# A change to a kernel

A Trainium2 kernel in raw Bass. Each change is traced through the code before it is run; then its result is given, and at the end why.

## The inputs

From the reference program:

~~~python
D_MODEL = 1024
BATCH = 1
SEQ = 512
DEPTH = 1
N_META = 16
BLOCK_Q = 128
EPS = 1e-6
NEG_INF = -1e30
SSM_WIDTH = D_MODEL // 2
SSM_GROUP = 16
SSM_GROUPS = SSM_WIDTH // SSM_GROUP
SSM_STATE = 64
DT_MIN = 1e-3
DT_MAX = 1e-1
ATT_HEADS = 4
QK_DIM = 64
V_DIM = 2 * QK_DIM
ATT_WIDTH = ATT_HEADS * V_DIM
QK_COLS = ATT_HEADS * 2 * QK_DIM
IN_COLS = SSM_WIDTH + 2 * QK_COLS + ATT_WIDTH + 2 * D_MODEL
SPLITS = (SSM_WIDTH,
          SSM_WIDTH + QK_COLS,
          SSM_WIDTH + 2 * QK_COLS,
          SSM_WIDTH + 2 * QK_COLS + ATT_WIDTH,
          SSM_WIDTH + 2 * QK_COLS + ATT_WIDTH + D_MODEL)
D_FF = ((8 * D_MODEL // 3 + 127) // 128) * 128
CONV_W = 3
DEPTH_2 = 2
GLA_HEADS = 4
GLA_DK = D_MODEL // 2 // GLA_HEADS
GLA_DV = D_MODEL // GLA_HEADS
GLA_GATE_RANK = 16
GLA_TAU = 16.0
GLA_CHUNK = 64
NSA_HEADS = 16
NSA_GROUPS = 4
NSA_HPG = NSA_HEADS // NSA_GROUPS
NSA_HEAD_DIM = D_MODEL // NSA_HEADS
CMP_BLOCK = 32
CMP_STRIDE = 16
CMP_HIDDEN = 256
SLC_BLOCK = 64
def setup_inputs(seed=0):
    out = dict(first_inputs(seed))
    for name, value in second_inputs(seed + 1).items():
        if name != "x":
            out[name + "_2"] = value
    return out
def setup_inputs(seed=0):
    import zlib
    import numpy as np
    out = dict(_drawn_inputs(seed))
    spreads = {}
    factors = {'ssm_a_re': 200.0,
     'ssm_glu_b': 8.0,
     'conv_b': 3.193,
     'gla_norm_g_2': 3.464,
     'nsa_cmp_pe_2': 3.792,
     'ssm_a_im': 10.739,
     'ssm_log_dt': 2.73,
     'ssm_b_re': 11.721,
     'ssm_b_im': 19.061,
     'ssm_c_re': 11.363,
     'ssm_c_im': 14.065}
    for name, (base, spread) in spreads.items():
        noise = np.random.default_rng([zlib.crc32(name.encode()), seed]).standard_normal(out[name].shape)
        drawn = base * np.exp(spread * noise) if base else spread * noise
        out[name] = __import__('jax').numpy.asarray(drawn.astype(out[name].dtype))
    for name, factor in factors.items():
        out[name] = (out[name] * factor).astype(out[name].dtype)
    return out
~~~

## The kernel

This version passes the check below. Parts that the changes do not touch are left out, as marked.

~~~python
from contextlib import ExitStack, contextmanager
import itertools
import math
import numpy as np
import concourse.bass as bass
from concourse import mybir
F32 = mybir.dt.float32
I32 = mybir.dt.int32
U32 = mybir.dt.uint32
F32R = mybir.dt.float32r
ALU = mybir.AluOpType
ACT = mybir.ActivationFunctionType
AX = mybir.AxisListType
P = 128
D = 1024
KD = D // P
SEQ = 512
# ... lines 18 to 20 left out
TT = SEQ // P
# ... lines 22 to 31 left out
GH = 4
# ... lines 33 to 36 left out
ALPHA = 4 ** 0.25
# ... lines 38 to 43 left out
FFN_LINE = 160
NX = SEQ // P - 1
SPLITS = 5
# ... lines 47 to 147 left out
class Split:
    def __init__(self, W, nc, homes, slabs, sizes, hi_done, lo_done, free_by):
        self.W, self.nc, self.homes, self.slabs, self.sizes = W, nc, homes, slabs, sizes
        self.hi_done, self.lo_done, self.free_by = hi_done, lo_done, free_by
    @staticmethod
    def in_turn(ws, n, read_by):
        slots = ws.shape[1]
        return [ws[:, q % slots] for q in range(n)], [None] * min(n, slots) + read_by[0:max(n - slots, 0)]
# ... lines 156 to 162 left out
    def lo(self, dve, q):
        dve.wait_ge(self.hi_done, q + 1)
        self.nc.vector.tensor_tensor(self.part(q, 1), self.W.slot(self.slabs[q])[:, 0:self.sizes[q]],
                                     self.homes[q][:, 0, 0:self.sizes[q]], ALU.subtract).then_inc(self.lo_done, 1)
        self.W.retired_by(self.slabs[q], self.lo_done, q + 1)
    def both(self, pe, q, view):
        pe.wait_ge(self.lo_done, q + 1)
        return [view(self.part(q, y)) for y in range(2)]
THREE = ((0, 0), (0, 1), (1, 0))
def slab_view(k, w):
    return lambda s: s[:, 0:k * w].rearrange("p (k w) -> p k w", k=k)
# ... lines 174 to 189 left out
class Program:
    def __init__(self, nc, A, places1, places2, root):
        self.nc, self.A, self.p1, self.p2, self.root, self.stage_sems = nc, A, places1, places2, root, []
        self.offset = {}
        self.ps = root.enter_context(nc.psum_tensor("ps", [P, 8, 512], F32))
        self.ring = self.sb(root, "ring", [P, RING, 2048])
        self.ident = self.sb(root, "ident", [P, P])
        self.h = self.sb(root, "h", [P, TT + 1, D])
        self.x_slots = nc.dram_tensor("x_slots", (NB * P, D), F32).ap()
        self.g_slots = nc.dram_tensor("g_slots", (NB * P, EG), F32).ap()
        self.s5_u = nc.dram_tensor("s5_u", (4, P, C8, NB8), F32).ap()
        self.s5_k = nc.dram_tensor("s5_k", (4, P, 240), F32).ap()
        self.s5_y = nc.dram_tensor("s5_y", (4, P, C8, NB8), F32).ap()
        self.y_slots = nc.dram_tensor("y_slots", (NB * P, D), F32).ap()
# ... lines 204 to 209 stand in the diff
        self.W.held = self.n_moe[0][NGRP * EG][0]
    @contextmanager
    def new_stage(self):
# ... lines 213 to 233 left out
    def over(self, name, shape, under, skip=0, dt=F32):
        return self.nc.alloc_sbuf_tensor_at(name, shape, dt, offset=self.offset[under] + skip)
# ... lines 236 to 296 left out
    def fm_product3(self, w, col, x, out, done, m=P):
# ... lines 298 to 302 left out
        return ins.then_inc(done, 1)
    def tm_product3(self, pe, S, q0, n, x, read, done, bank_free):
        for i in range(n):
            w = S.both(pe, q0 + i, slab_view(2, D))
            for kk in range(2):
                k = 2 * i + kk
                for t in range(TT):
                    if k == 0:
                        bank_free(t)
                    for a, b in THREE:
                        for hf in range(2):
                            ins = self.nc.tensor.matmul(self.ps[:, 2 * t + hf, :], x[a][:, k, P * t:P * (t + 1)].bitcast(F32R),
                                                        w[b][:, kk, hf * 512:hf * 512 + 512],
                                                        start=(k == 0 and a == b), stop=(k == 2 * n - 1 and a == 1))
                    if k == 2 * n - 1:
# ... lines 318 to 323 stand in the diff
            normed, turned, evac, lo_out, own = self.sems(tag, "normed", "turned", "evac", "lo_out", "own")
            def bank(t, hf):
# ... lines 326 to 334 left out
            def _(dve):
                def lo_part(t):
                    for hf in range(2):
                        q, c = slice(4 * hf, 4 * hf + 4), slice(P * t, P * (t + 1))
# ... lines 339 to 345 stand in the diff
                    nc.vector.scalar_tensor_tensor(h[:, t, :], h[:, t, :], st[:, 2, t:t + 1], bet, ALU.mult, ALU.add).then_inc(normed, 1)
                    if dstT is not None and t:
# ... lines 348 to 351 left out
            def _(pe):
                for t in range(TT if dstT is not None else 0):
                    pe.wait_ge(normed, t + 1)
# ... lines 355 to 359 left out
            def _(sp):
                W.send(sp)
                if to_dram is not None:
                    for t in range(TT):
                        sp.wait_ge(normed, t + 1)
                        sp.dma_start(to_dram[t * P:(t + 1) * P, :], h[:, t, :]).then_inc(self.out_stored, 16)
                    sp.wait_ge(self.out_stored, 16 * TT)
    def residual(self, link, t, new, centred, scale=ALPHA):
        st, y = self.lst, self.h[:, t, :].rearrange("p (a c) -> p a c", a=2)
        link(self.nc.vector.scalar_tensor_tensor(y, y, scale, new, ALU.mult, ALU.add, accum_out=st[:, 3, t:t + 1]))
        self.nc.vector.tensor_scalar(st[:, 4, t:t + 1], st[:, 3, t:t + 1], -1 / D, None, ALU.mult).then_inc(centred, 1)
    def squares(self, act, junk, centred):
        for t in range(TT):
            act.wait_ge(centred, t + 1)
            if t:
                act.wait_ge(self.squared, TT * (self.n_ln - 1) + t)
# ... lines 376 to 384 stand in the diff
    def centre_first(self, dve, link, gam):
        dve.wait_ge(self.ln_in, 32 * self.n_ln)
        for t in range(2):
            dve.wait_ge(self.squared, TT * (self.n_ln - 1) + t + 1)
            self.centre(dve, link, gam, t)
    def front_stage(self, m):
        nc, ps, W, A, h = self.nc, self.ps, self.W, self.A, self.h
        with self.new_stage() as ctx:
# ... lines 393 to 398 left out
            y, junk, g1 = ar[:, 0:2048].rearrange("p (a c) -> p a c", a=2), ar[:, 2048:3072], ar[:, 3072:4096]
# ... lines 400 to 593 left out
            def _(act):
# ... lines 595 to 618 left out
                for what, i in moves:
# ... lines 620 to 633 left out
                    elif what == "p":
# ... lines 635 to 637 left out
                        else:
# ... lines 639 to 643 left out
                            nc.scalar.activation(qkT[:, i - 4].rearrange("p (a c) -> p a c", a=2), src, ACT.Copy,
                                                 scale=gc[:, (i - 4) // 4:(i - 4) // 4 + 1]).then_inc(proj_out, 1)
# ... lines 646 to 962 left out
    def attend_stage(self, m):
        nc, ps, W = self.nc, self.ps, self.W
# ... lines 965 to 967 left out
        N = len(units)
# ... lines 969 to 973 left out
        with self.new_stage() as ctx:
# ... lines 975 to 980 left out
            m_done, s_done, s_read, maxed, exped, w_done, t_done, t_out, o_done, o_out, own = self.sems(
# ... lines 982 to 986 left out
            def _(pe):
                def attention(it):
# ... lines 989 to 1007 left out
                    if 0 <= u < N:
                        hd, i = units[u]
                        nq, nk, q0 = shape[i]
# ... lines 1011 to 1020 left out
                    if u >= 0:
                        hd, i = units[u]
                        nq, nk, q0 = shape[i]
# ... lines 1024 to 1032 left out
                for it in range(turns):
                    pieces, total, n_pass, n_step = attention(it), sum(0 <= u < N for u in (it, it - 2, it - 3)), 0, 0
                    passes = 24 * len(halves[it])
# ... lines 1036 to 1055 left out
            def _(act):
                for it in range(turns):
                    if it < N:
                        nq, nk, q0 = shape[units[it][1]]
                        act.wait_ge(maxed, it + 1)
                        for j in range(2):
                            x = s[0:nq, it % 3, j, 0:nk]
                            nc.scalar.activation(x, x, ACT.Exp, bias=st[0:nq, it % 3, j:j + 1],
                                                 accum_out=st[0:nq, it % 3, 2 + j:3 + j]).then_inc(exped, 1)
# ... lines 1065 to 1082 left out
            def _(dve):
# ... lines 1084 to 1086 left out
                for it in range(N + 4):
                    u = it - 4
                    if u >= 0:
                        hd, i = units[u]
                        nq, nk, q0 = shape[i]
                        dve.wait_ge(o_done, u + 1)
                        V.tensor_copy(oT[:, hd, q0:q0 + nq], ps[:, 5, 0:nq]).then_inc(o_out, 1)
                    if it < N:
                        hd, i = units[it]
                        nq, nk, q0 = shape[i]
# ... lines 1097 to 1109 left out
                    if 0 <= u < N:
                        nq, nk, q0 = shape[units[u][1]]
# ... lines 1112 to 1137 left out
    def mix_stage(self, m):
        nc, ps, W, A, h = self.nc, self.ps, self.W, self.A, self.h
        with self.new_stage() as ctx:
# ... lines 1141 to 1146 left out
            mean128, gb, sub, loads, loaded = m["mean128"], m["gb"], m["sub"], m["mx_loads"], m["mx_loaded"]
# ... lines 1148 to 1315 left out
            def _(act):
# ... lines 1317 to 1324 left out
                for i in range(4):
# ... lines 1326 to 1328 left out
                    nc.scalar.activation(sg[:, i % 2].rearrange("p (a c) -> p a c", a=2), pair(at["u", i]), ACT.Sigmoid,
                                         bias=gb[:, i:i + 1]).then_inc(u_out, 1)
# ... lines 1331 to 1527 left out
    def first_block(self, x):
        A, sb = self.A, self.sb
        with ExitStack() as at:
# ... lines 1531 to 1534 left out
            ws = self.sb_line(at, "mx_ws", [P, 2, 2, 2048], FFN_LINE)
# ... lines 1536 to 1539 left out
            read = [(m["proj_done"], f["p", 2 * i + 1] + 1) for i in range(6)] + [(m["proj_done"], f["t", 5 * j + 4] + 1) for j in range(2)]
            read += [(m["gate_done"], 4 * q + 4) for q in range(8)] + [(m["pr_done"], turn["u", 3] + 1)]
            read += [(m["pr_done"], turn[z, i] + 1) for z in "sa" for i in (3, 7)]
            homes, free_by = Split.in_turn(ws, 21, read)
# ... lines 1544 to 1560 left out
    def gla_project(self, m):
        nc, ps, W, A, h = self.nc, self.ps, self.W, self.A, self.h
        with self.new_stage() as ctx:
            sb = self.sb
            x, qd, kn, kt, rT, oT = (m["xh"], m["xl"]), m["qd"], m["kn"], m["kt"], m["r"], m["o"]
            v, oh, ol = m["v"], m["oh"], m["ol"]
# ... lines 1567 to 1577 left out
            ws = self.sb_line(ctx, "gp_ws", [P, 2, 2, 2048], 0)
            sq = kt[:, 2:4]
            loaded, start, qk_done, qk_out, low_done, low_out, z_done, z_out, e_done, cs_done, eb_done, dd_done, et_done, \
                v_read, v_done, v_out, r_done, r_out, hi_done, lo_done, e_free, own, actown, kt_done, kt_out, s_done, s_out, kv_done, st_done, \
                o_done, o_out, sq_done, sq_sum, mean_done, mean_out, rs, o_ready, oh_done, ol_done, go_read, y_done, y_out = self.sems(
                    "gp", "loaded", "start", "qk_done", "qk_out", "low_done", "low_out", "z_done", "z_out", "e_done",
                    "cs_done", "eb_done", "dd_done", "et_done", "v_read", "v_done", "v_out", "r_done", "r_out",
                    "hi_done", "lo_done", "e_free", "own", "act_own", "kt_done", "kt_out", "s_done", "s_out", "kv_done", "st_done",
                    "o_done", "o_out", "sq_done", "sq_sum", "mean_done", "mean_out", "rs", "o_ready", "oh_done", "ol_done", "go_read", "y_done", "y_out")
            loads = [(wup, A["gla_w_gate_up_2"][0]), (bg[:], A["gla_b_gate_2"].rearrange("o (t p) -> p (o t)", p=P)),
                     (restart, self.const(2, "restart")), (mask, self.const(2, "glamask")),
# ... lines 1589 to 1594 stand in the diff
            units = [(hd, p) for hd in range(GH) for p in range(4)]
            N = len(units)
            turns = range(-2, N + 3)
            passes = {it: range(192 * n // len(turns), 192 * (n + 1) // len(turns)) for n, it in enumerate(turns)}
            tiles_of = {it: [j for j in range(8) if it in passes and 24 * j + 23 in passes[it]] for it in range(-2, N + 6)}
            ybank = (0, 4, 6, 2)
            centred, zeroed = self.sems("gl", "centred", "zeroed")
            self.zeros_in = self.sem("zeros_in")
            self.n_ln += 1
            block = ctx.enter_context(nc.Block())
            def rows(n):
                return slice(64 * (n % 2), 64 * (n % 2) + 64)
# ... lines 1607 to 1609 left out
            def _(pe):
# ... lines 1611 to 1620 left out
                self.tm_product3(pe, S, 5, 4, x, v_read, v_done, lambda t: pe.wait_ge(qk_out, (5, 7, 8, 8)[t]))
                def groups(it):
# ... lines 1623 to 1630 left out
                    if 0 <= it < N:
                        hd, p = units[it]
                        if it == 0:
                            pe.wait_ge(kt_out, GH)
# ... lines 1635 to 1646 left out
                    if 1 <= it <= N:
# ... lines 1648 to 1652 left out
                        else:
                            pe.wait_ge(o_out, it - 1)
# ... lines 1655 to 1665 left out
                    if hd is not None:
                        pe.wait_ge(sq_sum, hd + 1)
                        if hd:
                            pe.wait_ge(mean_out, hd)
                        nc.tensor.matmul(ps[:, 3, :], mean, sq[:, 0], start=True, stop=True).then_inc(mean_done, 1)
                        yield
                for it in turns:
                    todo, total = groups(it), (it < 0) + (0 <= it < N) + (1 <= it <= N) + (head_of(it) is not None)
                    n_step = 0
                    for n_pass, x_pass in enumerate(passes[it]):
                        j, k = divmod(x_pass, 24)
                        if k == 0:
                            w = S.both(pe, 9 + j // 2, slab_view(KD, 256))
                            if j >= 2:
                                pe.wait_ge(r_out, j - 1)
                            else:
                                pe.wait_ge(v_out, 1)
                        a, b = THREE[k % 3]
# ... lines 1684 to 1686 left out
                        if k == KD - 1 and a == 1:
                            ins.then_inc(r_done, 1)
                        if n_step * len(passes[it]) <= total * n_pass and n_step < total:
                            next(todo)
# ... lines 1691 to 1721 stand in the diff
                S.hi(act, 1)
                act.wait_ge(low_done, 1)
                nc.scalar.copy(glow, ps[0:16, 0, :]).then_inc(low_out, 1)
# ... lines 1725 to 1731 left out
                for hd in range(GH):
                    act.wait_ge(z_out, hd + 1)
                    link(nc.scalar.activation(e[:, hd], e[:, hd], ACT.Exp, scale=-1.0))
                    nc.scalar.activation(e[:, hd], e[:, hd], ACT.Ln, bias=one[:]).then_inc(e_done, 1)
# ... lines 1736 to 1739 left out
                for hd in range(GH):
                    act.wait_ge(cs_done, hd + 1)
                    nc.scalar.activation(e[:, hd], X[:, hd], ACT.Exp, scale=1 / 16).then_inc(eb_done, 1)
                    act.wait_ge(dd_done, hd + 1)
                    nc.scalar.activation(kn[:, hd], X[:, hd], ACT.Exp, scale=-1 / 16).then_inc(eb_done, 1)
                    nc.scalar.activation(mn[:, hd], mn[:, hd], ACT.Exp, scale=-1 / 16).then_inc(et_done, 1)
# ... lines 1746 to 1756 left out
                for it in range(-2, N + 5):
# ... lines 1758 to 1761 left out
                    if 1 <= it <= N:
                        hd, p = units[it - 1]
                        act.wait_ge(o_done, it)
                        nc.scalar.copy(oT[:, 2 * hd:2 * hd + 2, P * p:P * p + P].rearrange("p a (n c) -> p n a c", n=2),
                                       ps[:, 6:8, 0:128].rearrange("p n (a c) -> p n a c", a=2)).then_inc(o_out, 1)
                        if p == 3:
                            act.wait_ge(o_out, it)
                            if hd:
                                act.wait_ge(rs, hd)
                            nc.scalar.activation(sq, oT[:, 2 * hd:2 * hd + 2], ACT.Square).then_inc(sq_done, 1)
                    for j in tiles_of[it]:
                        act.wait_ge(r_done, j + 1)
                        nc.scalar.activation(rT[:, j], ps[:, j % 2, :], ACT.Silu).then_inc(r_out, 1)
# ... lines 1775 to 1777 left out
                    if hd is not None:
# ... lines 1779 to 1782 left out
                        nc.scalar.activation(rr, ps[:, 3, :], ACT.Ln, bias=eps[:]).then_inc(mean_out, 1)
                        act.wait_ge(mean_out, hd + 1)
                        nc.scalar.activation(rr, rr, ACT.Exp, scale=-0.5).then_inc(rs, 1)
                    hd = head_of(it - 2)
                    if hd is not None:
                        for a in range(2):
                            act.wait_ge(o_ready, 2 * hd + a + 1)
                            nc.scalar.copy(oh[:, GH * a + hd].bitcast(F32R), oT[:, 2 * hd + a]).then_inc(oh_done, 1)
                for q in range(15, 17):
# ... lines 1792 to 1798 stand in the diff
                V = nc.vector
                V.memset(one[:], 1.0).then_inc(start, 1)
                V.memset(eps[:], LN_EPS).then_inc(start, 1)
# ... lines 1802 to 1806 left out
                for hd in range(GH):
# ... lines 1808 to 1812 left out
                for hd in range(GH):
                    dve.wait_ge(e_done, hd + 1)
                    dve.wait_ge(z_out, GH)
# ... lines 1816 to 1841 left out
                for it in range(N + 6):
                    if it < N:
                        hd, p = units[it]
                        dve.wait_ge(s_done, it + 1)
                        if it >= 2:
                            dve.wait_ge(o_done, it - 1)
                        V.copy_predicated(Sm[:, it % 2, :], mask.bitcast(U32), ps[:, 2, 0:64]).then_inc(s_out, 1)
                        for n in (2 * p, 2 * p + 1):
                            dve.wait_ge(kv_done, 2 * it + n % 2 + 1)
                            new = state[:, (n + 1) % 4]
                            if n == 0:
                                if it:
                                    dve.wait_ge(st_done, 2 * it)
                                V.tensor_copy(new, ps[:, 4, 0:256]).then_inc(st_done, 1)
                            else:
                                dve.wait_ge(st_done, 2 * it + n % 2)
                                if n % 2 and it:
                                    dve.wait_ge(o_done, it)
                                V.scalar_tensor_tensor(new, state[:, n % 4], m["dec"][:, hd, n:n + 1], ps[:, 4 + n % 2, 0:256],
                                                       ALU.mult, ALU.add).then_inc(st_done, 1)
# ... lines 1862 to 1868 left out
                    if hd is not None:
                        dve.wait_ge(rs, hd + 1)
                        for a in range(2):
                            y = oT[:, 2 * hd + a]
                            link(V.scalar_tensor_tensor(y, y, gn[:, a:a + 1], rr, ALU.mult, ALU.mult))
                            dve.wait_ge(r_out, 2 * hd + a + 1)
                            V.tensor_tensor(y, y, rT[:, 2 * hd + a], ALU.mult).then_inc(o_ready, 1)
                    hd = head_of(it - 3)
                    if hd is not None:
                        for a in range(2):
                            dve.wait_ge(oh_done, 2 * hd + a + 1)
                            V.tensor_tensor(ol[:, 2 * hd + a].bitcast(F32R), oT[:, 2 * hd + a], oh[:, GH * a + hd], ALU.subtract).then_inc(ol_done, 1)
                for q in range(15, 17):
# ... lines 1882 to 1891 stand in the diff
                    pool.dma_start(to, frm).then_inc(loaded, 16)
                pool.wait_ge(st_done, 2 * N)
                for to, frm in m["ln_loads"]:
                    pool.dma_start(to, frm).then_inc(self.ln_in, 16)
                pool.wait_ge(o_done, N)
                zero = m["xT"][:, 2:4].rearrange("p a c -> p (a c)")
                nc.gpsimd.memset(m["xT"][:, 2:6], 0.0).then_inc(zeroed, 1)
# ... lines 1899 to 1901 left out
                pool.dma_start(self.y_slots[P * (NB - 2):P * NB, :].rearrange("(b p) d -> p b d", p=P),
                               m["xT"][:, 2:6].rearrange("p (b a) c -> p b (a c)", b=2)).then_inc(self.zeros_in, 16)
# ... lines 1904 to 1908 left out
    def moe_stage(self, tag, units, next_held, xT, yb, first, ln_loads):
        nc, ps, W, A, h = self.nc, self.ps, self.W, self.A, self.h
        with self.new_stage() as ctx:
# ... lines 1912 to 1917 left out
            gs, eq, over = (sb(ctx, f"{tag}_{n}", [P, 16]) for n in ("gs", "eq", "over"))
# ... lines 1919 to 1933 left out
            rows = xT[:].rearrange("p k c -> p (k c)").rearrange("p (t d) -> p t d", t=TT)
# ... lines 1935 to 1942 left out
            ws = sb(ctx, tag + "_ws", [P, SPLITS, 2, 2048])
            onehot = sb(ctx, tag + "_onehot", [P, TT, 2 * P])
# ... lines 1945 to 1951 stand in the diff
            LAST = NB - 2
            hot_flat = onehot[:].rearrange("p t c -> p (t c)")
# ... lines 1954 to 1958 left out
            (loaded, zeroed, ones_set, rows_in, lg_done, s_out, g_done, cum_done, gid_done, slot_done, sent, xt_done, xt_hi, xt_lo,
             hi_done, lo_done, slab_read, sg_out, h_done, t_done, t_hi, t_lo, d_done, y_out, y_in, h_out, own) = self.sems(
                tag, "loaded", "zeroed", "ones_set", "rows_in", "lg_done", "s_out", "g_done", "cum_done", "gid_done", "slot_done",
# ... lines 1962 to 1974 left out
            def part(q, y):
                return ws[:, q % SPLITS, y].bitcast(F32R)
            @block.tensor
# ... lines 1978 to 1984 stand in the diff
                                pe.wait_ge(evac, 2 * (t - 2) + k // 4 + 1)
                            ins = nc.tensor.transpose(ps[:, b, P * (k % 4):P * (k % 4) + P], h[:, t, k * P:(k + 1) * P], self.ident[:])
# ... lines 1987 to 2240 left out
            def _(pool):
# ... lines 2242 to 2259 left out
                for to, frm in ln_loads:
                    pool.dma_start(to, frm).then_inc(ln_in, 16)
            @block.vector
            def _(dve):
# ... lines 2264 to 2277 left out
                def lo(q):
# ... lines 2279 to 2282 left out
                    if down[q]:
                        ins = V.tensor_tensor(part(q, 1), x, ws[:, q % SPLITS, 0], ALU.subtract)
                    else:
                        o, x0 = (y.rearrange("p (k j w) -> p j k w", k=4, j=2) for y in (part(q, 1), ws[:, q % SPLITS, 0]))
# ... lines 2287 to 2290 left out
                    dve.wait_ge(xt_hi, 2 * (blk - 2) + q + 1)
                    o, x0 = (xbT[:, blk % 2, y, 4 * q:4 * q + 4, :].rearrange("p k c -> p (k c)") for y in (1, 0))
                    V.tensor_tensor(o.bitcast(F32R), ps[:, 7, :], x0, ALU.subtract).then_inc(xt_lo, 1)
# ... lines 2294 to 2305 stand in the diff
                                    rh[:, t].rearrange("p (k q) -> p k q", k=KD), ALU.subtract).then_inc(rl_done, 1)
                rest_x(0)
                rest_x(1)
                lo(0)
                dve.wait_ge(loaded, 16 * len(loads))
                dve.wait_ge(s_out, 1)
# ... lines 2312 to 2436 left out
    def second_block(self, out, held):
        A, sb = self.A, self.sb
        with ExitStack() as ctx:
            xT = sb(ctx, "xT", [P, KD, SEQ])
            gb = sb(ctx, "ln_gb", [P, 2, D])
# ... lines 2442 to 2466 left out
            m.update({"qT": sb(at, "nqT", [P, KD, SEQ]), "kd": sb(at, "nkd", [P, 2, NG, SEQ]),
                      "vsw": sb(at, "nvsw", [P, TT, 512]), "gates": sb(at, "ngates", [P, TT, 48]),
                      "kcT": sb(at, "nkcT", [P, NG, NCMP])})
# ... lines 2470 to 2481 left out
    def nsa_project(self, m):
        nc, ps, W, A, h = self.nc, self.ps, self.W, self.A, self.h
        with self.new_stage() as ctx:
# ... lines 2485 to 2491 left out
            ws = self.sb_line(ctx, "np_ws", [P, 2, 2, 2048], 0)
# ... lines 2493 to 2496 left out
            normed, turned, x_hi, x_lo = self.sems("np", "normed", "turned", "x_hi", "x_lo")
# ... lines 2498 to 2506 left out
            homes = [ws[:, 0], ws[:, 1], q_place, k_place, ws[:, 0], ws[:, 1], q_place] + [ws[:, i % 2] for i in range(4)]
            free_by = [None, None, None, None, (v_done, TT), (v_done, TT), (g_done, 1)] + [(pr_done, n) for n in (4, 6, 10, 12)]
# ... lines 2509 to 2573 left out
            def _(act):
# ... lines 2575 to 2578 left out
                def value_out(t):
                    act.wait_ge(v_done, t + 1)
                    nc.scalar.copy(m["vsw"][:, t, :], ps[:, t, :]).then_inc(v_out, 1)
# ... lines 2582 to 2610 left out
            def _(dve):
                link = Chain(dve, own)
                V = nc.vector
                def norm(t):
                    if t >= 2:
                        self.centre(dve, link, m["gb"][:, 0], t)
                    V.scalar_tensor_tensor(h[:, t, :], h[:, t, :], self.lst[:, 2, t:t + 1], m["gb"][:, 1], ALU.mult, ALU.add).then_inc(normed, 1)
                def rest_tile(t):
                    for hf in range(2):
# ... lines 2620 to 2626 stand in the diff
                rest_tile(0)
                S.lo(dve, 1)
                norm(2)
# ... lines 2630 to 2633 left out
                dve.wait_ge(normed, TT)
# ... lines 2635 to 2638 left out
                for it, (kind, n, i, what) in enumerate(tiles):
# ... lines 2640 to 2656 left out
                    scale = 0.125 if what[0] == "q" else 1.0
# ... lines 2658 to 2660 left out
                    V.scalar_tensor_tensor(t2[:, 0], raw[:, s], scale, cos[:], ALU.mult, ALU.mult).then_inc(cosd, 1)
# ... lines 2662 to 2665 left out
                        V.tensor_tensor(m["qT"][:, what[1], :], t2[:, 0], t2[:, 1], ALU.add).then_inc(rope_done, 1)
# ... lines 2667 to 2700 left out
        nc, ps, W, A = self.nc, self.ps, self.W, self.A
# ... lines 2702 to 2821 left out
    def nsa_attention(self, m):
        nc, ps, W = self.nc, self.ps, self.W
        with self.new_stage() as ctx:
            sb = self.sb
            qT, kd, vsw, gates, vc, pcT, kcT = m["qT"], m["kd"], m["vsw"], m["gates"], m["vc"], m["pcT"], m["kcT"]
# ... lines 2827 to 2829 left out
            p = m["xT"][:, 0:6].rearrange("p (s e) c -> p s e c", e=2)
            pT = m["gb"][:].rearrange("p s (e c) -> p s e c", e=2)
            oh, ol = (sb(ctx, "na_" + n, [P, KD, SEQ]) for n in ("oh", "ol"))
            ws = sb(ctx, "na_ws", [P, 2, 2, 2048])
            st = sb(ctx, "na_st", [P, 4, 8])
            cb, ib, cmask = m["cb"], m["ib"], m["cmask"]
            s_done, maxed, exped, scaled, t_done, t_out, pv_done, o_done, hi_out, lo_out, \
                hi_done, lo_done, w_read, y_done, centred, own = self.sems(
                    "na", "s_done", "maxed", "exped", "scaled", "t_done", "t_out",
                    "pv_done", "o_done", "hi_out", "lo_out", "hi_done", "lo_done", "w_read", "y_done", "centred", "own")
            c_zeroed, c_read, c_shifted, c_exped, c_scaled = self.sems("nc", "zeroed", "read", "shifted", "exped", "scaled")
            CT = (2, 3, 6, 7)
# ... lines 2842 to 2848 stand in the diff
            def banks_free(pe):
                def free(t):
                    if t == 0:
                        pe.wait_ge(exped, 2 * N)
                        pe.wait_ge(lo_out, KD - 1)
                    elif t == 2:
                        pe.wait_ge(t_out, 2 * N)
                    elif t == 3:
                        pe.wait_ge(lo_out, KD)
                return free
            @block.tensor
            def _(pe):
                for it in range(N + 5):
                    if it < N:
# ... lines 2863 to 2881 left out
                        ins.then_inc(s_done, 1)
# ... lines 2883 to 2905 left out
                    if 0 <= n < N:
# ... lines 2907 to 2912 left out
                        for b in range(i + 1):
                            for e in range(2):
# ... lines 2915 to 2921 stand in the diff
                    n = it - 3
                    if 0 <= n < N:
# ... lines 2924 to 2933 left out
                    if it < N:
# ... lines 2935 to 2937 left out
                        for e in range(2):
                            nc.scalar.activation(p[:, it % 3, e, 0:nk], ps[:, 2 * s + e, 0:nk], ACT.Exp, bias=st[:, it % 4, e:e + 1],
                                                 accum_out=st[:, it % 4, 2 + e:3 + e]).then_inc(exped, 1)
                    if it - 1 in CT:
                        c = CT.index(it - 1)
                        act.wait_ge(c_shifted, c + 1)
                        nc.scalar.activation(pc[c][:, :, 0:NCMP], pc[c][:, :, 0:NCMP], ACT.Exp).then_inc(c_exped, 1)
                    if it - 1 in product_of:
                        u = product_of[it - 1]
                        act.wait_ge(o_done, u + 1)
                        nc.scalar.copy(oh[:, u].bitcast(F32R), ps[:, 6 + u % 2, :]).then_inc(hi_out, 1)
                    if it in (20, 36):
                        S.hi(act, it // 16 - 1)
# ... lines 2951 to 2957 stand in the diff
                V = nc.vector
                link(V.memset(self.lst[:], 0.0))
                g4 = gates[:].rearrange("p t (h c) -> p t h c", c=3)
                for it in range(N + 8):
                    if it < N:
                        i = units[it][2]
                        s, nk = it % 2, P * (i + 1)
                        dve.wait_ge(s_done, it + 1)
# ... lines 2966 to 3005 left out
                    if it - 2 in product_of:
                        u = product_of[it - 2]
                        dve.wait_ge(hi_out, u + 1)
                        V.tensor_tensor(ol[:, u].bitcast(F32R), ps[:, 6 + u % 2, :], oh[:, u], ALU.subtract).then_inc(lo_out, 1)
                    if it in (22, 38):
# ... lines 3011 to 3020 stand in the diff
                    nc.gpsimd.memset(pc[i], 0.0).then_inc(c_zeroed, 1)
                pool.wait_ge(pv_done, N)
                for to, frm in m["ln_loads"]:
                    pool.dma_start(to, frm).then_inc(self.ln_in, 16)
# ... lines 3025 to 3059 left out
~~~

## The check

Each version is built for the chip and then run in the instruction-level simulator with its race detector on. The run must end, and the outputs must be finite and agree with the reference within bounds. A version can fail by a data race, a semaphore race, a deadlock, NaN or inf, wrong values, a read of memory that it has not written, or a refusal by the build. The simulator fills memory that was never written with NaN and refuses most reads of bytes that still belong to an earlier tile.

## Change 1, to the kernel above

~~~diff
--- before.py
+++ after.py
@@ -204,6 +204,7 @@
         self.W = Weights(self.ring, self.sems("slab_landed", *range(RING)), self.sem("slab_used"))
         self.out_stored = self.sem("out_stored")
         self.ln_in, self.squared, self.rooted, self.n_ln = self.sem("ln_in"), self.sem("ln_squared"), self.sem("ln_rooted"), 0
+        self.n_roots, self.root_of = 0, [0] * TT
         self.stage_sems = []
         self.group = [None] * NX
         self.weight_order()
@@ -318,6 +319,25 @@
                         ins.then_inc(done, 1)
             if i < n - 1:
                 ins.then_inc(read, 1)
+    def output_by_tile(self, pe, S, q0, lhs, banks, read, done, bank_free):
+        def passes(i, t):
+            w = S.both(pe, q0 + i, slab_view(2, D))
+            for kk in range(2):
+                if i == 0 and kk == 0:
+                    bank_free(t)
+                for a, b in THREE:
+                    for hf in range(2):
+                        ins = self.nc.tensor.matmul(self.ps[:, banks[t] + hf, :], lhs(i, kk, a)[:, P * t:P * (t + 1)].bitcast(F32R),
+                                                    w[b][:, kk, hf * 512:hf * 512 + 512], start=(i == 0 and kk == 0 and a == b),
+                                                    stop=(i == 3 and kk == 1 and a == 1))
+            return ins
+        for i in range(2):
+            for t in range(TT):
+                ins = passes(i, t)
+            ins.then_inc(read, 1)
+        for t in range(TT):
+            passes(2, t)
+            passes(3, t).then_inc(done, 1)
     def norm_stage(self, tag, gam, bet, dstT=None, dstT_lo=None, to_dram=None):
         nc, ps, W, h, st = self.nc, self.ps, self.W, self.h, self.lst
         with self.new_stage() as ctx:
@@ -339,7 +359,7 @@
                         dve.wait_ge(evac, 2 * t + hf + 1)
                         nc.vector.tensor_tensor(dstT_lo[:, q, c].bitcast(F32R), bank(t, hf), dstT[:, q, c], ALU.subtract).then_inc(lo_out, 1)
                 link = Chain(dve, own)
-                dve.wait_ge(self.rooted, 2 * self.n_ln)
+                dve.wait_ge(self.rooted, self.root_of[TT - 1])
                 for t in range(TT):
                     if t >= 2:
                         self.centre(dve, link, gam, t)
@@ -376,9 +396,34 @@
             self.nc.scalar.activation(junk, self.h[:, t, :], ACT.Square, bias=self.lst[:, 4, t:t + 1],
                                       accum_out=self.lst[:, 0, t:t + 1]).then_inc(self.squared, 1)
         act.wait_ge(self.squared, TT * self.n_ln)
-        self.nc.scalar.activation(self.lst[:, 1], self.lst[:, 0], ACT.Ln, bias=self.lneps[:], scale=1 / D).then_inc(self.rooted, 1)
-        act.wait_ge(self.rooted, 2 * self.n_ln - 1)
-        self.nc.scalar.activation(self.lst[:, 2], self.lst[:, 1], ACT.Exp, scale=-0.5).then_inc(self.rooted, 1)
+        self.roots(act, slice(0, TT))
+    def roots(self, act, t):
+        self.nc.scalar.activation(self.lst[:, 1, t], self.lst[:, 0, t], ACT.Ln, bias=self.lneps[:], scale=1 / D).then_inc(self.rooted, 1)
+        act.wait_ge(self.rooted, self.n_roots + 1)
+        self.nc.scalar.activation(self.lst[:, 2, t], self.lst[:, 1, t], ACT.Exp, scale=-0.5).then_inc(self.rooted, 1)
+        self.n_roots += 2
+        for x in range(TT)[t]:
+            self.root_of[x] = self.n_roots
+    def squares_by_tile(self, act, junk, centred):
+        for t in range(TT):
+            act.wait_ge(centred, t + 1)
+            self.nc.scalar.activation(junk, self.h[:, t, :], ACT.Square, bias=self.lst[:, 4, t:t + 1],
+                                      accum_out=self.lst[:, 0, t:t + 1]).then_inc(self.squared, 1)
+            act.wait_ge(self.squared, TT * (self.n_ln - 1) + t + 1)
+            self.roots(act, slice(t, t + 1))
+    def norm_first(self, dve, link, done, new, centred, gam, bet):
+        for t in range(TT):
+            dve.wait_ge(done, t + 1)
+            self.residual(link, t, new(t), centred)
+            if t == 0:
+                dve.wait_ge(self.ln_in, 32 * self.n_ln)
+            if t < 2:
+                self.norm_tile(dve, link, gam, bet, t)
+        self.norm_tile(dve, link, gam, bet, 2)
+    def norm_tile(self, dve, link, gam, bet, t):
+        dve.wait_ge(self.rooted, self.root_of[t])
+        self.centre(dve, link, gam, t)
+        return link(self.nc.vector.scalar_tensor_tensor(self.h[:, t, :], self.h[:, t, :], self.lst[:, 2, t:t + 1], bet, ALU.mult, ALU.add))
     def centre(self, dve, link, gam, t):
         x = self.h[:, t, :]
         link(self.nc.vector.scalar_tensor_tensor(x, x, self.lst[:, 4, t:t + 1], gam, ALU.add, ALU.mult))
@@ -1589,6 +1634,8 @@
                      (gn[:], A["gla_norm_g_2"].rearrange("o (a p) -> p (o a)", p=P))]
             homes, free_by = Split.in_turn(ws, 17, [(low_done, 1)] + [(qk_done, 2 * i + 2) for i in range(4)] + [(v_read, i + 1) for i in range(3)]
                                            + [(v_done, TT)] + [(r_done, 2 * i + 2) for i in range(4)] + [(go_read, i + 1) for i in range(3)])
+            homes[15:17] = [v.rearrange("p k c -> p (k c)").rearrange("p (y c) -> p y c", y=2) for v in x]
+            free_by[15:17] = [(r_done, 8)] * 2
             S = Split(W, nc, homes, self.n_glow + self.n_gqk + self.n_gv + self.n_gr + self.n_go, [KD * 16] + [2048] * 16, hi_done, lo_done,
                       free_by)
             bank = (5, 6, 7, 0, 1, 2, 3, 4)
@@ -1691,31 +1738,22 @@
                             n_step += 1
                     for _ in todo:
                         pass
-                for hd in range(GH):
-                    w = S.both(pe, 13 + hd, slab_view(2, D))
-                    pe.wait_ge(ol_done, 2 * hd + 2)
-                    for kk in range(2):
-                        for t in range(TT):
-                            if hd == 0 and kk == 0:
-                                if t == 0:
-                                    pe.wait_ge(r_out, 8)
-                                elif t == 1:
-                                    pe.wait_ge(st_done, 2 * N)
-                                elif t == 2:
-                                    pe.wait_ge(o_out, N)
-                                else:
-                                    pe.wait_ge(s_out, N)
-                                    pe.wait_ge(mean_out, GH)
-                            for a, b in THREE:
-                                for hf in range(2):
-                                    lhs = (oh[:, GH * kk + hd], ol[:, 2 * hd + kk])[a]
-                                    ins = nc.tensor.matmul(ps[:, ybank[t] + hf, :], lhs[:, P * t:P * (t + 1)].bitcast(F32R),
-                                                           w[b][:, kk, hf * 512:hf * 512 + 512], start=(hd == 0 and kk == 0 and a == b),
-                                                           stop=(hd == GH - 1 and kk == 1 and a == 1))
-                            if hd == GH - 1 and kk == 1:
-                                ins.then_inc(y_done, 1)
-                    if hd < GH - 1:
-                        ins.then_inc(go_read, 1)
+                def bank_free(t):
+                    if t == 0:
+                        pe.wait_ge(r_out, 8)
+                    elif t == 1:
+                        pe.wait_ge(st_done, 2 * N)
+                    elif t == 2:
+                        pe.wait_ge(o_out, N)
+                    else:
+                        pe.wait_ge(s_out, N)
+                        pe.wait_ge(mean_out, GH)
+                def lhs(i, kk, a):
+                    if a:
+                        return ol[:, 2 * i + kk]
+                    pe.wait_ge(ol_done, 2 * i + 2)
+                    return oh[:, GH * kk + i]
+                self.output_by_tile(pe, S, 13, lhs, ybank, go_read, y_done, bank_free)
             @block.scalar
             def _(act):
                 S.hi(act, 0)
@@ -1792,7 +1830,7 @@
                     S.hi(act, q)
                 act.preload_act_table_set("natural_log_exp_and_others")
                 act.wait_ge(y_done, 1)
-                self.squares(act, m["xT"][:, 0:2].rearrange("p a c -> p (a c)"), centred)
+                self.squares_by_tile(act, m["xT"][:, 0:2].rearrange("p a c -> p (a c)"), centred)
             @block.vector
             def _(dve):
                 link = Chain(dve, own)
@@ -1882,10 +1920,7 @@
                     S.lo(dve, q)
                 link(V.memset(self.lneps[:], LN_EPS))
                 link(V.memset(self.lst[:], 0.0))
-                for t in range(TT):
-                    dve.wait_ge(y_done, t + 1)
-                    self.residual(link, t, ps[:, ybank[t]:ybank[t] + 2, :], centred)
-                self.centre_first(dve, link, m["gb"][:, 0])
+                self.norm_first(dve, link, y_done, lambda t: ps[:, ybank[t]:ybank[t] + 2, :], centred, m["gb"][:, 0], m["gb"][:, 1])
             @block.gpsimd
             def _(pool):
                 for to, frm in loads:
@@ -1945,7 +1980,7 @@
             rh, rl = (ws[:, 3 + y].rearrange("p a (t c) -> p (a t) c", t=2) for y in range(2))
             normed, turned, evac, rs, rh_done, rl_done, hot, xp_done, xp_out, gate_done, gw_done, aown = self.sems(
                 tag, "normed", "turned", "evac", "rs", "rh_done", "rl_done", "hot", "xp_done", "xp_out", "gate_done", "gw_done", "aown")
-            ln_in, squared, lst, n_ln = self.ln_in, self.squared, self.lst, self.n_ln
+            ln_in, squared, lst, last_root = self.ln_in, self.squared, self.lst, self.root_of[TT - 1]
             self.n_ln += 1
             hot_done, hot_out, yh_out, yl_out, back_done, centred = self.sems(
                 tag, "hot_done", "hot_out", "yh_out", "yl_out", "back_done", "centred")
@@ -1978,7 +2013,8 @@
             def _(pe):
                 for t in range(TT + 2):
                     if t < TT:
-                        pe.wait_ge(normed, t + 1)
+                        if t == TT - 1:
+                            pe.wait_ge(normed, 1)
                         for k in range(KD):
                             b = 2 * (t % 2) + k // 4
                             if t >= 2 and k % 4 == 0:
@@ -2294,12 +2330,10 @@
                 V.memset(ones[:], 1.0).then_inc(ones_set, 1)
                 V.memset(gsel[:], 0.0).then_inc(ones_set, 1)
                 V.memset(wr[:, :, NE:32], 0.0).then_inc(ones_set, 1)
-                dve.wait_ge(self.rooted, 2 * n_ln)
-                for t in range(TT):
-                    if t >= 2:
-                        self.centre(dve, link, yb[:, 0], t)
-                    V.scalar_tensor_tensor(h[:, t, :], h[:, t, :], lst[:, 2, t:t + 1], yb[:, 1], ALU.mult, ALU.add).then_inc(normed, 1)
-                dve.wait_ge(normed, TT)
+                dve.wait_ge(self.rooted, last_root)
+                self.centre(dve, link, yb[:, 0], TT - 1)
+                V.scalar_tensor_tensor(h[:, TT - 1, :], h[:, TT - 1, :], lst[:, 2, TT - 1:TT], yb[:, 1], ALU.mult, ALU.add).then_inc(normed, 1)
+                dve.wait_ge(normed, 1)
                 def rest_x(t):
                     dve.wait_ge(rh_done, t + 1)
                     V.tensor_tensor(rl[:, t].bitcast(F32R).rearrange("p (k q) -> p k q", k=KD), h[:, t, :].rearrange("p (q k) -> p k q", k=KD),
@@ -2620,7 +2654,7 @@
                         q, c = slice(4 * hf, 4 * hf + 4), slice(P * t, P * (t + 1))
                         dve.wait_ge(x_hi, 2 * t + hf + 1)
                         V.tensor_tensor(x[1][:, q, c].bitcast(F32R), turned_bank(t, hf), x[0][:, q, c], ALU.subtract).then_inc(x_lo, 1)
-                dve.wait_ge(self.rooted, 2 * self.n_ln)
+                dve.wait_ge(self.rooted, self.root_of[TT - 1])
                 norm(0)
                 S.lo(dve, 0)
                 norm(1)
@@ -2842,7 +2876,8 @@
             product_of = {16 if u == 0 else 8 * u + 12: u for u in range(NH // 2)}
             units = [(u, j, i) for u in range(NH // 2) for j in range(2) for i in (3, 2, 1, 0)]
             N, PAIR = len(units), 8
-            homes, free_by = Split.in_turn(ws, 4, [(w_read, q + 1) for q in range(4)])
+            homes = [ws[:, 0], ws[:, 1]] + [self.over("na_" + n, [P, 2, 2048], n)[:] for n in ("nqT", "nkd")]
+            free_by = [None, None, (s_done, N), (s_done, N)]
             S = Split(W, nc, homes, self.n_no, [2048] * 4, hi_done, lo_done, free_by)
             self.n_ln += 1
             block = ctx.enter_context(nc.Block())
@@ -2915,7 +2950,7 @@
                                 ins = nc.tensor.matmul(ps[64 * e:64 * e + 64, bank, P * i:P * (i + 1)], vsw[:, b, c:c + 64],
                                                        pT[:, n % 2, e, P * b:P * (b + 1)], start=(n % PAIR == 0 and b == 0), stop=False)
                         ins.then_inc(pv_done, 1)
-                self.tm_product3(pe, S, 0, 4, (oh, ol), w_read, y_done, banks_free(pe))
+                self.output_by_tile(pe, S, 0, lambda i, kk, a: (oh, ol)[a][:, 2 * i + kk], range(0, 8, 2), w_read, y_done, banks_free(pe))
             @block.scalar
             def _(act):
                 for it in range(N + 7):
@@ -2951,7 +2986,7 @@
                 S.hi(act, 2)
                 S.hi(act, 3)
                 act.preload_act_table_set("natural_log_exp_and_others")
-                self.squares(act, qT[:, 0:2].rearrange("p a c -> p (a c)"), centred)
+                self.squares_by_tile(act, vsw[:, 0:2].rearrange("p a c -> p (a c)"), centred)
             @block.vector
             def _(dve):
                 link = Chain(dve, own)
@@ -3011,10 +3046,7 @@
                         S.lo(dve, it // 16 - 1)
                 S.lo(dve, 2)
                 S.lo(dve, 3)
-                for t in range(TT):
-                    dve.wait_ge(y_done, t + 1)
-                    self.residual(link, t, ps[:, 2 * t:2 * t + 2, :], centred)
-                self.centre_first(dve, link, m["gb"][:, 0])
+                self.norm_first(dve, link, y_done, lambda t: ps[:, 2 * t:2 * t + 2, :], centred, m["gb"][:, 0], m["gb"][:, 1])
             @block.gpsimd
             def _(pool):
                 for i in range(TT):
~~~

### Trace

1. The hunks, in order.
- `Program.__init__`: adds `n_roots = 0` and `root_of = [0]*TT`, trace-time counters only.
- `output_by_tile`: a matmul schedule over all eight PSUM banks. It increments `read` twice and `done` four times.
- `norm_stage`: waits on `root_of[TT-1]` instead of `2*n_ln`.
- `squares`, `roots`, `squares_by_tile`, `norm_first`, `norm_tile`: `lst` rows 0, 1, 2 and 4, tiles of `h`, and `squared`, `rooted`, `centred`, `ln_in`.
- GLA: homes 15 and 16 move into `xh` and `xl`, freed by `(r_done, 8)`. The output product, squares and residual calls change.
- MoE: PE waits on `normed` once, and DVE normalises tile 3 only.
- `nsa_project`: a new `rooted` count.
- NSA attention: homes 2 and 3 lie over `nqT` and `nkd`, junk moves to `vsw`, and the product and norm calls change.

2. Do the `rooted` counts agree? `squares` calls `roots(slice(0, TT))`: Ln gives n+1, the wait is `n_roots + 1`, Exp gives n+2, and all four `root_of` entries become n+2. With by-tile roots from n: tile 0 waits n+1 and records n+2, tile 1 waits n+3 and records n+4, tile 3 records n+8. All increments come from ScalarE, whose queue the Trainium skill (PSUM page) calls strict FIFO. Each wait for the Ln value is met only after that Ln. `squared` still rises by four per norm, so `TT * self.n_ln` in a later `squares` stays true.

3. Is `root_of` read at the right trace time? In GLA and NSA attention the scalar body stands before the vector body, so `norm_tile` reads fresh entries if bodies are traced in text order. MoE saves `last_root` before its own `squares` can change it. The printed `norm_stage` and `nsa_project` waits were on `2 * self.n_ln`, where a stage that calls `squares` raises `n_ln` itself. They consume the previous stage's count, as `root_of[TT - 1]` does. Closed by the `last_root` capture and the body order.

4. Can `norm_first` deadlock? DVE at t=0 waits `y_done` 1, runs `residual`, which increments `centred` to 1, then waits for `rooted` of tile 0. From other engines, ACT waits only `centred` 1 for it, and in GLA also `y_done` 1. At t=1 `centred` becomes 2, and so on. At t=2 there is only the residual, at t=3 the residual, then `norm_tile(2)` waits for n+6, which needs `centred` 3. The `ln_in` wait needs Pool loads behind `st_done` 2N or `pv_done` N, both before the output product ends. No cycle.

5. Do ACT and DVE collide in `h` or `lst`? ACT's square reads `h[:, t]` and `lst[:, 4, t]`. `centre(t)` rewrites `h[:, t]` after `rooted` of t, and that Exp follows `wait_ge(self.squared, ...)`. Meanwhile DVE's `residual(3)` writes column 3 of rows 3 and 4, while ACT touches column 2 of rows 0, 1, 2; for t = 0 and 1, `norm_tile(t)` waits for `rooted` of t before `residual(t+1)`. The junk buffer is rewritten only after the previous square has been waited for. The final scale reads `h` after `link` on the centring. The mean scalar in `lst[:, 4, t]` is ordered through `centred`, `squared` and `rooted`, which answers the skill's warning in the Vector page on same-engine reads after writes.

6. `output_by_tile`, first trip: i=0, t=0, kk=0 calls `bank_free(0)`, then (a,b)=(0,0) starts two banks; (0,1) and (1,0) accumulate. kk=1 adds. Then t=1, 2, 3. `start` occurs once per bank, so no later clear hits an open sum. i=1 repeats the tiles. Then t=0 does i=2 and i=3, `stop` at i=3, kk=1, a=1, and `done` becomes 1. The last tile gives 4. Each tile gets 4*2*3 products per half, as before.

7. Are PE operands ready? GLA: `lhs` waits `ol_done` 2i+2 when a=0, first in `THREE`, and that argument is evaluated before the matmul is emitted. The indices `GH*kk + i` and `2*i + kk` are the old ones. NSA: `bank_free(0)` gives `lo_out` 7, covering oh/ol 0 and 1 for i=0. t=3 gives `lo_out` 8 before i=1. The bank waits are the same per tile with banks (0,4,6,2) and 0,2,4,6. DVE reads a finished tile's two banks while PE writes other banks, so no collision.

8. GLA homes. The read list has 1+4+3+1+4+3=16 entries, of which 15 are used after two None. `free_by[13]` is `(r_done, 6)` and `[14]` is `(r_done, 8)`. Entries 15 and 16 become `(r_done, 8)`. `xh` flattened is 8*512=4096 elements, split to [P,2,2048], which fits `part`. The last r pass is j=7, and its increment is the eighth; q/k, low and v products precede it on PE. Both halves of `x` are thus free for `hi` and `lo`.

9. Could something else use that memory late? Pool's memset of `xT[:, 2:6]` waits only `o_done` N, a matmul of turn N, while r passes that read `x` run through turn N+2. If `xh` or `xl` lay there, the passing version would race, so they are apart from it. The `oh`, `ol`, `oT` and `rT` writes start while `x` is still being read, so they are apart too. The allocation of `xh` is left out, and whether `v.rearrange` is called on an access pattern or a handle is therefore not printed. That remains a small build risk.

10. GLA progress: ACT `hi(15)` waits `r_done` 8, which PE reaches without slab 15. DVE `lo(15)` and `lo(16)` precede `norm_first`. Nothing now waits on `go_read`, so its count of 2 harms nothing.

11. NSA homes: `nqT` is 8*512=4096 and `nkd` is 2*4*512=4096 words, exactly [P,2,2048] each. N = 8*2*4 = 64. Slabs 0 and 1 are split at it=20 and 36 in `ws`. Slabs 2 and 3 wait `s_done` 64, after which no printed matmul reads `qT` or `kd`. ACT reaches `hi(2)` after its loop, and PE reached s_done 64 at it=63. No cycle. Some PE lines of this loop are left out.

12. Junk: the old place `qT[:, 0:2]` would now destroy slab 2, and the new one is `vsw[:, 0:2]`, 1024 words. Its readers are the PV matmuls, earlier on PE than `y_done` 1; DVE waits `y_done` 1 before `centred` 1, which ACT waits. Closed.

13. MoE: tiles 0 to 2 come finished from the earlier stage. Each was passed through `link`, and `norm_tile(2)` is DVE's last work there. PE transposes them without a wait, relying on the stage end, as buffers re-laid per stage also do. Tile 3 waits `normed` 1, which the single scale increments. Tile 3 was not centred before, and MoE centres it once. Gains: `gb` had both loads after `ln_in` 32*n_ln, and `pT` over `gb` was finished by `pv_done` N.

14. Did another consumer keep the old `normed` count? The printed waits are PE's and DVE's, both changed to 1. ACT's MoE lines and any other use of `n_ln` are left out. The verdict cannot rest on them.

15. Weighing: no printed line yields a race, a cycle or a wrong sum. The riskiest new accesses are the slab halves written over `xh`/`xl` and over `nqT`/`nkd`; they close with `free_by[15:17] = [(r_done, 8)] * 2` and `(s_done, N)`. The forecast is a pass, with the unprinted allocation and ACT lines as the remaining doubt.

Verdict before the run: it passes the check (chance of passing: 82 in 100).

### Result

The version passed the check.

## Why change 1 passed

A near version deadlocked:

~~~text
DeadlockException: Deadlock detected!
simulate(): machine quiescent with 19 timeline(s) still parked — deadlock:
  core 0 I-10801: parked on SemWait { wait: SyncWait { sync_type: semaphore, id: 157, ant_name: Some("m0_normed"), wait_mode: sem_ge_imm, wait_value: Some(1), wait_reg: None }, receive_overhead_ns: 12 }
  core 0 I-12330: parked on SemWait { wait: SyncWait { sync_type: semaphore, id: 158, ant_name: Some("m0_turned"), wait_mode: sem_ge_imm, wait_value: Some(7), wait_reg: None }, receive_overhead_ns: 8 }
[cut]
~~~

From that version to this one:

~~~diff
--- before.py
+++ after.py
@@ -1981,5 +1981,5 @@
             normed, turned, evac, rs, rh_done, rl_done, hot, xp_done, xp_out, gate_done, gw_done, aown = self.sems(
                 tag, "normed", "turned", "evac", "rs", "rh_done", "rl_done", "hot", "xp_done", "xp_out", "gate_done", "gw_done", "aown")
-            ln_in, squared, lst, n_ln = self.ln_in, self.squared, self.lst, self.n_ln
+            ln_in, squared, lst, last_root = self.ln_in, self.squared, self.lst, self.root_of[TT - 1]
             self.n_ln += 1
             hot_done, hot_out, yh_out, yl_out, back_done, centred = self.sems(
@@ -2331,5 +2331,5 @@
                 V.memset(gsel[:], 0.0).then_inc(ones_set, 1)
                 V.memset(wr[:, :, NE:32], 0.0).then_inc(ones_set, 1)
-                dve.wait_ge(self.rooted, self.root_of[TT - 1])
+                dve.wait_ge(self.rooted, last_root)
                 self.centre(dve, link, yb[:, 0], TT - 1)
                 V.scalar_tensor_tensor(h[:, TT - 1, :], h[:, TT - 1, :], lst[:, 2, TT - 1:TT], yb[:, 1], ALU.mult, ALU.add).then_inc(normed, 1)
~~~

The easiest place to break was the wait on `rooted` in the MoE vector body. `root_of` is Python state, changed while instructions are traced. `roots` overwrites all four entries when the MoE stage's own closing squares are traced. That call is not printed, but the stage's `self.n_ln += 1` and `centred` point to it.

The passing version takes `last_root` from `self.root_of[TT - 1]` at the head of the stage, before any engine body is traced. The wait therefore asks for the total that the previous stage reaches.

The near version read `self.root_of[TT - 1]` inside the vector body. If the scalar body is traced first, as in the stages printed with both, that read gives the previous total plus 2. Those two increments come only at the end of this stage. DVE then never reaches tile 3's `.then_inc(normed, 1)`.

The message agrees. I-10801 is parked on `m0_normed` at 1, which PE awaits before tile 3. I-12330 is parked on `m0_turned` at 7; tiles 0 to 2 give 6 at two halves a tile, so it likely awaits tile 3's first half on the scalar side. That side is then short of its own roots, which closes the cycle. The deciding rule comes from the code: a wait value is fixed when its line is traced. The chip was not run.

The trace in hindsight. The forecast was right. Step 3 decided it: "MoE saves `last_root` before its own `squares` can change it" is the line that the near version lacked, although step 15 ranked the slab homes as riskier. Recounted: roots by tile end at n+8, `free_by[14]` is `(r_done, 8)`, N is 64 in NSA attention, and `turned` would stand at 6 before tile 3 at two increments a tile, which are not printed. The pass settles, for the simulator, the build doubt of step 9 and the left-out scalar lines of step 14. Step 9 placed `xh` and `xl` by inference from the passing version, step 11 rested partly on left-out PE lines, and step 13 relied on the unprinted stage end and `Chain`.

To carry over. When a change replaces a computed wait value by a counter that tracing itself advances, check at which point of the trace each wait reads it, and that a stage waiting for the previous stage's total captures it before its own bodies advance the counter.
